# A change to a kernel

A Trainium2 kernel in Tile for eight cores. Each change is traced through the code before it is run; then its result is given, and at the end why.

## The inputs

From the reference program:

~~~python
D_MODEL = 1024
BATCH = 1
SEQ = 512
DEPTH = 2
GRID_W = 64
HEAD_DIM = 64
EPS = 1e-6
NA_HEADS = 6
NA_WIN_H = 8
NA_WIN_W = 16
A_WIDTH = NA_HEADS * HEAD_DIM
MLA_HEADS = 6
MLA_Q_RANK = 256
MLA_KV_RANK = 128
MLA_NOPE = 64
MLA_ROPE = 32
MLA_QK = MLA_NOPE + MLA_ROPE
MLA_V = 64
B_WIDTH = MLA_HEADS * MLA_V
ROPE_THETA = 10000.0
Q_BLOCK = 128
CONV_GROUPS = 4
CONV_CH = CONV_GROUPS * HEAD_DIM
CONV_W = 3
C_WIDTH = CONV_CH
D_MIX = A_WIDTH + B_WIDTH + C_WIDTH
IN_SIZES = (A_WIDTH, A_WIDTH, A_WIDTH, MLA_Q_RANK, MLA_KV_RANK, MLA_ROPE, C_WIDTH, C_WIDTH, C_WIDTH)
IN_COLS = sum(IN_SIZES)
N_EXPERTS = 16
EXPERT_FF = 1024
CAPACITY_FACTOR = 2
kernel_name = 'hybrid_natten_mla_shortconv_ec_moe'
_drawn_inputs = setup_float32
def setup_float32(seed: int = 0) -> dict:
    key = jax.random.key(0)
    ks = jax.random.split(key, 22)
    f32 = jnp.float32
    def nrm(k, shape, scale):
        return jax.random.normal(k, shape, f32) * scale
    def gain(k, shape):
        return 1.0 + 0.05 * jax.random.normal(k, shape, f32)
    res_scale = (2 * DEPTH) ** -0.5
    return {
        'x': nrm(ks[0], (BATCH, SEQ, D_MODEL), 1.0),
        'norm_mix': gain(ks[1], (DEPTH, D_MODEL)),
        'w_in': nrm(ks[2], (DEPTH, D_MODEL, IN_COLS), D_MODEL ** -0.5),
        'q_norm_a': gain(ks[3], (DEPTH, HEAD_DIM)),
        'k_norm_a': gain(ks[4], (DEPTH, HEAD_DIM)),
        'rpb': nrm(ks[5], (DEPTH, NA_HEADS, 2 * NA_WIN_H - 1, 2 * NA_WIN_W - 1), 0.1),
        'cq_norm': gain(ks[6], (DEPTH, MLA_Q_RANK)),
        'w_uq': nrm(ks[7], (DEPTH, MLA_Q_RANK, MLA_HEADS * MLA_QK), MLA_Q_RANK ** -0.5),
        'ckv_norm': gain(ks[8], (DEPTH, MLA_KV_RANK)),
        'w_ukv': nrm(ks[9], (DEPTH, MLA_KV_RANK, MLA_HEADS * (MLA_NOPE + MLA_V)), MLA_KV_RANK ** -0.5),
        'q_norm_b': gain(ks[10], (DEPTH, MLA_QK)),
        'k_norm_b': gain(ks[11], (DEPTH, MLA_QK)),
        'conv_w': nrm(ks[12], (DEPTH, CONV_W, CONV_CH), CONV_W ** -0.5),
        'out_norm': gain(ks[13], (DEPTH, D_MIX)),
        'w_out': nrm(ks[14], (DEPTH, D_MIX, D_MODEL), D_MIX ** -0.5 * res_scale),
        'norm_ffn': gain(ks[15], (DEPTH, D_MODEL)),
        'w_router': nrm(ks[16], (DEPTH, D_MODEL, N_EXPERTS), D_MODEL ** -0.5),
        'b_router': nrm(ks[17], (DEPTH, N_EXPERTS), 0.01),
        'w_gate': nrm(ks[18], (DEPTH, N_EXPERTS, D_MODEL, EXPERT_FF), D_MODEL ** -0.5),
        'w_up': nrm(ks[19], (DEPTH, N_EXPERTS, D_MODEL, EXPERT_FF), D_MODEL ** -0.5),
        'w_down': nrm(ks[20], (DEPTH, N_EXPERTS, EXPERT_FF, D_MODEL), EXPERT_FF ** -0.5),
    }
def setup_float32(seed=0):
    import zlib
    import numpy as np
    out = dict(_drawn_inputs(seed))
    spreads = {}
    factors = {'b_router': 22.387}
    for name, (base, spread) in spreads.items():
        noise = np.random.default_rng([zlib.crc32(name.encode()), seed]).standard_normal(out[name].shape)
        drawn = base * np.exp(spread * noise) if base else spread * noise
        out[name] = jnp.asarray(drawn.astype(out[name].dtype))
    for name, factor in factors.items():
        out[name] = (out[name] * factor).astype(out[name].dtype)
    return out
def setup_inputs():
    return {k: jnp.asarray(v).astype(jnp.bfloat16) for k, v in setup_float32(0).items()}
~~~

## The kernel

This version passes the check below. Parts that the changes do not touch are left out, as marked.

~~~python
import ml_dtypes
import numpy as np
import concourse.bass as bass
from concourse import mybir
F32 = mybir.dt.float32
BF = mybir.dt.bfloat16
ALU = mybir.AluOpType
AF = mybir.ActivationFunctionType
AX = mybir.AxisListType
ALL = ("core_a", "core_b", "hbm")
GROUPS = [list(range(8))]
NEG = -30000.0
EPS = 1e-6
NRING = 13
def input_shard_spec():
    s = (None, ALL, None, None)
    return {"w_gate": s, "w_up": s, "w_down": s, "conv_w": (None, None, ALL)}
def _consts():
    bfd = ml_dtypes.bfloat16
    p = np.arange(128)
    hi, lo = p // 64, p % 64
    ident = np.eye(128, dtype=np.float32)
    iota = np.broadcast_to(np.arange(64, dtype=np.float32), (128, 64))
    cl, r = lo // 8, lo % 8
    krsel = np.zeros((128, 64), np.float32)
    for i in range(32):
        krsel[i, i] = 1.0
        krsel[(i + 16) % 32, 32 + i] = 1.0
    cbf = np.concatenate([ident, iota, krsel], axis=1).astype(bfd)
    oneh = np.zeros((8, 248), np.float32)
    for rr in range(8):
        oneh[7 - rr, 120 + rr] = 1.0
    J = (lo[:, None] == lo[None, :]).astype(np.float32)
    M0 = J * (hi[:, None] == 0)
    M1 = J * (hi[:, None] == 1)
    BO = (hi[:, None] == hi[None, :]).astype(np.float32)
    I2 = (lo[:, None] == np.arange(64)[None, :]).astype(np.float32)
    R = np.arange(8)
    idx = (r[None, :64] * 64 + R[:, None] * 8 + cl[None, :64]).astype(np.float32)
    idxrow = np.broadcast_to(idx.reshape(1, 512), (128, 512))
    idxcol = idx[:, lo].T
    nn = np.where(hi == 0, 256.0, 128.0)[:, None]
    one = np.ones((128, 1))
    eps = np.concatenate([nn * EPS, np.sqrt(nn), one * EPS, one * 64 * EPS, one * 96 * EPS, one * 256 * EPS, one * 384 * EPS, one], axis=1)
    cf = np.concatenate([J, eps, BO, M0, M1, I2, np.ones((128, 128)), idxcol], axis=1).astype(np.float32)
    inv = 10000.0 ** (-np.arange(16, dtype=np.float32) / 16)
    T = np.arange(4)[None, :] * 128 + p[:, None]
    s = (T % 8) * 64 + T // 8
    ang = s[:, :, None].astype(np.float32) * inv[None, None, :]
    co, si = np.cos(ang), np.sin(ang)
    rot = np.concatenate([co, co, -si, si], axis=2).astype(np.float32)
    c = np.arange(4)[None, :] * 16 + p[:, None] // 8
    st = np.clip(c - 8, 0, 48)
    kc = np.arange(4)[:, None] * 16 - 8 + np.arange(32)[None, :]
    ok = (kc[None] >= st[:, :, None]) & (kc[None] < st[:, :, None] + 16)
    mask = np.repeat(np.where(ok, 0.0, NEG), 8, axis=2)
    return cbf, cf, oneh.astype(bfd), rot, mask.astype(bfd), idxrow.astype(np.float32).copy()
def bc(ap, n):
    return ap.unsqueeze(len(ap.shape)).to_broadcast(list(ap.shape) + [n])
def kernel(tc, ins, outs):
    nc = tc.nc
    V, A, G, T, SP = nc.vector, nc.scalar, nc.gpsimd, nc.tensor, nc.sync
    cbf_np, cf_np, oneh_np, rot_np, mask_np, idxrow_np = _consts()
    cbf_d = nc.inline_tensor(cbf_np, "cbf_c")
    cf_d = nc.inline_tensor(cf_np, "cf_c")
    oneh_d = nc.inline_tensor(oneh_np, "oneh_c")
    rot_d = nc.inline_tensor(rot_np, "rot_c")
    mask_d = nc.inline_tensor(mask_np, "mask_c")
    idxrow_d = nc.inline_tensor(idxrow_np, "idxrow_c")
    pid = nc.partition_id()
    hd = pid % 6
    cvD = [nc.dram_tensor(f"cvD{l}", [8, 32, 64], BF) for l in range(2)]
    def dap(name, off, dims):
        return bass.AP(ins[name], off, dims)
    def sync_dep(a, b):
        tc.add_manual_dep(a.ins, b.ins.name, mybir.DependencyInfo(mybir.DependencyClass.Sync, mybir.DependencyReason.DATA), reason="pace")
    with tc.sbuf_pool(name="sb", bufs=1) as sb, tc.sbuf_pool(name="wk", bufs=2) as wk, tc.sbuf_pool(name="f2p", bufs=4) as f2p, tc.sbuf_pool(name="rg", bufs=NRING) as rg, tc.psum_pool(name="pp", bufs=8) as pp:
        def ps(dt=F32):
            return pp.tile([128, 512 if dt == F32 else 1024], dt, name="ps", tag="ps")
        def f2(name):
            return f2p.tile([128, 512], F32, name=name, tag="f2")
        stream = []
        def wdma(out, in_):
            d = SP.dma_start(out=out, in_=in_)
            stream.append(d)
            if len(stream) > 3:
                sync_dep(d, stream[-4])
            return d
        ring = {}
# ... lines 90 to 95 left out
        def load_unit(u):
            w = rg.tile([128, 8, 512], BF, name="ring", tag="ring")
# ... lines 98 to 123 left out
            return ds
        def prefetch(n, gate=None):
            for _ in range(n):
                if nxt[0] < len(units):
                    ds = load_unit(units[nxt[0]])
                    if gate is not None:
                        for d in ds[:4]:
                            sync_dep(d, gate)
                        gate = None
                    nxt[0] += 1
        A.preload_act_table_set("natural_log_exp_and_others")
        xb = sb.tile([128, 512], BF, name="xb")
        xv = ins["x"][0].rearrange("(r n c) (h f) -> n h c r f", r=8, n=8, c=8, h=2)
        A.dma_start(out=xb[0:64, :], in_=xv[bass.ds(pid, 1), 0].squeeze(0))
        xd = SP.dma_start(out=xb[64:128, :], in_=xv[bass.ds(pid, 1), 1].squeeze(0))
        cf = sb.tile([128, cf_np.shape[1]], F32, name="cf")
        grow = sb.tile([128, 2, 2, 512], BF, name="grow")
        cbf = sb.tile([128, cbf_np.shape[1]], BF, name="cbf")
        A.dma_start(out=cf[:, 0:136], in_=cf_d[:, 0:136])
        for h in range(2):
            gd = A.dma_start(out=grow[h * 64:(h + 1) * 64, 0], in_=dap("norm_mix", h * 512, [[0, 64], [1024, 2], [1, 512]]))
        A.dma_start(out=cbf[:], in_=cbf_d[:, :])
        prefetch(1)
        prefetch(1, gd)
        prm = sb.tile([32, 128], BF, name="prm")
        G.memset(prm[:], 0.0)
        G.dma_start(out=prm[0:4, :], in_=ins["cq_norm"][:, :].rearrange("l (h p) -> (l h) p", p=128))
        G.dma_start(out=prm[4:6, :], in_=ins["ckv_norm"][:, :])
        wuq_b = sb.tile([128, 2, 2, 96], BF, name="wuq_b")
        for l in range(2):
            G.dma_start(out=wuq_b[:, l], in_=ins["w_uq"][l].rearrange("(k p) c -> p k c", p=128)[:, :, bass.ds(hd * 96, 96)])
        wukv = sb.tile([128, 2, 128], BF, name="wukv")
        G.dma_start(out=wukv[:], in_=ins["w_ukv"][:, :, bass.ds(hd * 128, 128)].rearrange("l p c -> p l c"))
        G.dma_start(out=prm[6:8, 0:64], in_=ins["q_norm_a"][:, :])
        G.dma_start(out=prm[8:10, 0:64], in_=ins["k_norm_a"][:, :])
        G.dma_start(out=prm[10:12, 0:96], in_=ins["q_norm_b"][:, :])
        G.dma_start(out=prm[12:14, 0:96], in_=ins["k_norm_b"][:, :])
        G.dma_start(out=prm[14:20, 0:32], in_=ins["conv_w"][:, :, :].rearrange("l t c -> (l t) c"))
        G.dma_start(out=prm[20:24, :], in_=dap("out_norm", 768, [[1024, 2], [128, 2], [1, 128]]))
        prg = sb.tile([12, 128], BF, name="prg")
# ... lines 164 to 166 left out
        SP.dma_start(out=cf[:, 136:], in_=cf_d[:, 136:])
        rot = f2("rot")
        SP.dma_start(out=rot[:, 0:256].rearrange("p (b c) -> p b c", b=4), in_=rot_d[:, :, :])
        ropg = sb.tile([128, 2, 2, 32], BF, name="ropg")
        for i, nm in enumerate(("q_norm_b", "k_norm_b")):
            SP.dma_start(out=ropg[:, i], in_=dap(nm, 64, [[0, 128], [96, 2], [1, 32]]))
        w16 = sb.tile([8, 2, 6, 248], BF, name="w16", tag="bigB")
        for l in range(2):
            SP.dma_start(out=w16[:, l], in_=dap("rpb", l * 2790, [[31, 8], [465, 6], [1, 248]]))
        oneh = sb.tile([8, 248], BF, name="oneh")
        SP.dma_start(out=oneh[:], in_=oneh_d[:, :])
        mask = sb.tile([128, 4, 256], BF, name="mask", tag="Sm")
        SP.dma_start(out=mask[:], in_=mask_d[:, :, :])
        brow = sb.tile([128, 2, 16], BF, name="brow")
        wr = sb.tile([128, 2, 8, 16], BF, name="wr")
        idxrow = f2("idxrow")
        def late_params(gate):
            d = SP.dma_start(out=brow[:], in_=dap("b_router", 0, [[0, 128], [16, 2], [1, 16]]))
            sync_dep(d, gate)
            for l in range(2):
                SP.dma_start(out=wr[:, l], in_=ins["w_router"][l].rearrange("(k p) e -> p k e", p=128))
            for h in range(2):
                SP.dma_start(out=grow[h * 64:(h + 1) * 64, 1], in_=dap("norm_ffn", h * 512, [[0, 64], [1024, 2], [1, 512]]))
            SP.dma_start(out=idxrow[:], in_=idxrow_d[:, :])
        J = cf[:, 0:128]
        neps, sqn, e1, e64, e96, e256, e384, ec1 = (cf[:, 128 + i:129 + i] for i in range(8))
        BO = cf[:, 136:264]
        M = [cf[:, 264:392], cf[:, 392:520]]
# ... lines 195 to 197 left out
        ident = cbf[:, 0:128]
        iota = cbf[:, 128:192]
        krsel = cbf[0:32, 192:256]
        x = sb.tile([128, 512], F32, name="x")
        V.tensor_copy(x[:], xb[:])
        def allgather(out_ap, in_ap, pat, key="repeat"):
            with tc.collective(replica_groups=GROUPS, shared_outs=[out_ap], sems=1) as cc:
                inc = cc.remote_dma_broadcast_einops(out_ap, in_ap, remote_sem=cc.sems[0], **{key: pat})
                cc.wait_inc(cc.sems[0], inc if isinstance(inc, int) else 16, acquire=[out_ap])
        def rsq(out, in_, bias, scale=1.0):
            A.activation(out, in_, AF.Ln, bias=bias, scale=scale)
            A.activation(out, out, AF.Exp, scale=-0.5)
        def norm(gi, l):
            junk = wk.tile([128, 512], BF, name="junk", tag="junk")
            ss = wk.tile([128, 1], F32, name="ss", tag="ss")
            A.activation(junk[:], x[:], AF.Square, scale=1.0 / 32.0, accum_out=ss[:])
            p = ps()
            T.matmul(p[:, 0:1], lhsT=J, rhs=ss[:], start=True, stop=True)
            r = wk.tile([128, 1], F32, name="r", tag="r")
            rsq(r[:], p[:, 0:1], e1)
            hn = sb.tile([128, 512], BF, name="hn", tag="hn")
            V.scalar_tensor_tensor(out=hn[:], in0=x[:], scalar=r[:], in1=grow[:, gi, l, :], op0=ALU.mult, op1=ALU.mult)
            pt = ps(BF)
            for c in range(4):
                T.transpose(pt[:, c * 128:(c + 1) * 128], hn[:, c * 128:(c + 1) * 128], ident)
            hT = sb.tile([128, 4, 128], BF, name="hT", tag="hT")
            V.tensor_copy(hT[:].rearrange("p c t -> p (c t)"), pt[:, 0:512])
            return hn, hT
        def softmax(S, n, lsum, j):
            nm = wk.tile([128, 1], F32, name="nm", tag="nm")
            V.tensor_reduce(out=nm[:], in_=S[:, 0:n], axis=AX.X, op=ALU.max, negate=True)
            P = wk.tile([128, 512], BF, name="P", tag="P")
            A.activation(P[:, 0:n], S[:, 0:n], AF.Exp, bias=nm[:], accum_out=lsum[:, j:j + 1])
            return P
        X = sb.tile([128, 256], BF, name="Xc")
        G.memset(X[64:128, 0:128], 0.0)
        kTa = sb.tile([64, 640], BF, name="kTa")
        G.memset(kTa[:, 0:64], 0.0)
        G.memset(kTa[:, 576:640], 0.0)
        vx = sb.tile([128, 4, 64], BF, name="vx")
        G.memset(vx[0:64, 3], 0.0)
        G.memset(vx[64:128, 0], 0.0)
        up = sb.tile([32, 528], BF, name="up")
        G.memset(up[:, 0:1], 0.0)
        G.memset(up[:, 527:528], 0.0)
        pc = sb.tile([128, 32], F32, name="pc")
        pg = sb.tile([128, 12], F32, name="pg")
        gka = sb.tile([64, 2], F32, name="gka")
        gkb = sb.tile([96, 2], F32, name="gkb")
        gcv = sb.tile([128, 4], F32, name="gcv")
        dgw = sb.tile([32, 6, 32], BF, name="dgw")
        rope = sb.tile([128, 2, 2, 4, 64], F32, name="rope")
        wuq = sb.tile([128, 2, 2, 128], BF, name="wuq")
        w16t = sb.tile([8, 2, 47, 8], BF, name="w16t")
        biasM = sb.tile([128, 2, 4, 256], BF, name="biasM")
        tau = sb.tile([128, 8, 512], BF, name="tau")
        def derive():
            pt = ps(BF)
            T.transpose(pt[:, 0:32], prm[:], ident[0:32, 0:32])
            T.transpose(pt[:, 32:44], prg[:], ident[0:12, 0:12])
            V.tensor_copy(pc[:], pt[:, 0:32])
            V.tensor_scalar(out=pg[:], in0=pt[:, 32:44], scalar1=384.0 ** 0.5, scalar2=None, op0=ALU.mult)
            for l in range(2):
                for k in range(2):
                    for (o0, o1, i0, i1) in ((0, 96, 0, 96), (96, 112, 80, 96), (112, 128, 64, 80)):
                        V.tensor_scalar(out=wuq[:, l, k, o0:o1], in0=wuq_b[:, l, k, i0:i1], scalar1=pc[:, 2 * l + k:2 * l + k + 1], scalar2=None, op0=ALU.mult)
                V.tensor_scalar(out=wukv[:, l], in0=wukv[:, l], scalar1=pc[:, 4 + l:5 + l], scalar2=None, op0=ALU.mult)
            V.tensor_tensor(out=gka[:], in0=pc[0:64, 6:8], in1=pc[0:64, 8:10], op=ALU.mult)
            V.tensor_scalar(out=gka[:], in0=gka[:], scalar1=8.0, scalar2=None, op0=ALU.mult)
            V.memset(gkb[:], 96.0 ** 0.5)
            V.tensor_tensor(out=gkb[0:64, :], in0=pc[0:64, 10:12], in1=pc[0:64, 12:14], op=ALU.mult)
            V.tensor_scalar(out=gkb[0:64, :], in0=gkb[0:64, :], scalar1=96.0 ** 0.5, scalar2=None, op0=ALU.mult)
            V.tensor_scalar(out=gcv[:], in0=pc[:, 20:24], scalar1=16.0, scalar2=None, op0=ALU.mult)
            for t in range(6):
                V.tensor_scalar(out=dgw[:, t], in0=ident[0:32, 0:32], scalar1=pc[0:32, 14 + t:15 + t], scalar2=None, op0=ALU.mult)
            rv = rot[:, 0:256].rearrange("p (b c) -> p b c", b=4)
            for l in range(2):
                for i in range(2):
                    for o0, o1, i0, i1 in ((0, 32, 0, 32), (32, 48, 16, 32), (48, 64, 0, 16)):
                        G.tensor_tensor(out=rope[:, i, l, :, o0:o1], in0=rv[:, :, o0:o1], in1=ropg[:, i, l, i0:i1].unsqueeze(1).to_broadcast([128, 4, i1 - i0]), op=ALU.mult)
            V.memset(w16t[:], 0.0)
        def derive_bias(l):
            V.tensor_copy(w16t[:, l, 8:39], w16[:, l, bass.ds(hd, 1), :].squeeze(1).rearrange("p (k o) -> p o k", k=8))
            pb = ps()
            for c in range(16):
                T.matmul(pb[:, 0:256], lhsT=oneh[:, 120 - 8 * c:248 - 8 * c], rhs=w16t[:, l, 15 - c:47 - c, :].rearrange("p o k -> p (o k)"), start=(c == 0), stop=(c == 15))
            V.tensor_tensor(out=biasM[:, l], in0=mask[:], in1=pb[:, 0:256].unsqueeze(1).to_broadcast([128, 4, 256]), op=ALU.add)
        def derive_tau():
            for R in range(8):
                V.tensor_scalar(out=tau[:, R, :], in0=idxrow[:], scalar1=idxcol[:, R:R + 1], scalar2=-1e-36, op0=ALU.is_lt, op1=ALU.mult)
        for l in range(2):
            wl, wn = ring["lat", l], ring["na", l]
            hn, hT = norm(0, l)
            agT = sb.tile([128, 8, 4, 128], BF, name="agT", tag="bigA")
            allgather(agT[:].rearrange("p r c t -> p r (c t)"), hT[:].rearrange("p c t -> p (c t)"), "R p f -> S p R f")
            def hk(k):
                return hT[:, k % 4, (k // 4) * 64:(k // 4) * 64 + 64]
            def ak(R, k):
                return agT[:, R, k % 4, (k // 4) * 64:(k // 4) * 64 + 64]
            P3 = ps()
            for k in range(8):
                T.matmul(P3[0:64, 0:256], lhsT=hk(k), rhs=wl[:, k, 0:256], start=(k == 0), stop=(k == 7))
                T.matmul(P3[64:128, 128:288], lhsT=hk(k), rhs=wl[:, k, 256:416], start=(k == 0), stop=(k == 7))
            st = wk.tile([128, 1], F32, name="st", tag="st")
            junk = wk.tile([128, 512], BF, name="junk", tag="junk")
            A.activation(junk[0:64, 0:256], P3[0:64, 0:256], AF.Square, accum_out=st[0:64, :])
            A.activation(junk[64:128, 0:128], P3[64:128, 128:256], AF.Square, accum_out=st[64:128, :])
            V.tensor_copy(X[64:128, 0:32], P3[64:128, 256:288])
            rc_ = wk.tile([128, 1], F32, name="rc_", tag="rc_")
# ... lines 307 to 312 left out
            cT = sb.tile([128, 256], BF, name="cT", tag="cT")
            V.tensor_copy(cT[:], pt[:, 0:256])
            agL = sb.tile([128, 8, 2, 128], BF, name="agL", tag="agL")
# ... lines 316 to 318 left out
            PA, PV = ps(), ps()
# ... lines 320 to 327 left out
            sqa = f2("sqa")
            A.activation(sqa[:], PA[:], AF.Square)
            ssa = wk.tile([128, 8], F32, name="ssa", tag="ssa")
            V.tensor_reduce(out=ssa[:], in_=sqa[:].rearrange("p (j c) -> p j c", j=8), axis=AX.X, op=ALU.add)
            ra_ = wk.tile([128, 8], F32, name="ra_", tag="ra_")
            rsq(ra_[:], ssa[:], e64)
            ah = sb.tile([128, 8, 64], BF, name="ah", tag="ah")
            V.tensor_tensor(out=ah[:], in0=PA[:].rearrange("p (j c) -> p j c", j=8), in1=bc(ra_[:], 64), op=ALU.mult)
            PQ, PK = ps(), ps()
            for b in range(4):
                for k in range(2):
                    for g in range(2):
                        T.matmul(PQ[g * 64:g * 64 + 64, b * 128:b * 128 + 128], lhsT=agL[:, 2 * b + g, k, 0:64], rhs=wuq[:, l, k, :], start=(k == 0), stop=(k == 1))
                for g in range(2):
                    o = slice(g * 64, g * 64 + 64)
                    gate = T.matmul(PK[o, b * 128:b * 128 + 64], lhsT=agL[:, 2 * b + g, 1, 64:128], rhs=wukv[:, l, 0:64], start=True, stop=True)
                    T.matmul(PV[o, b * 128 + 64:b * 128 + 128], lhsT=agL[:, 2 * b + g, 1, 64:128], rhs=wukv[:, l, 64:128], start=True, stop=True)
                    T.matmul(PK[o, b * 128 + 64:b * 128 + 128], lhsT=agL[0:32, 2 * b + g, 0, 64:128], rhs=krsel, start=True, stop=True)
            if l == 0:
                late_params(gate)
                derive_bias(0)
            prefetch(5, gate)
            pta = ps(BF)
            for b in range(4):
                for i in range(2):
                    T.transpose(pta[0:64, i * 512 + b * 128:i * 512 + b * 128 + 128], ah[:, 2 * b + i, :], ident)
            qTa = sb.tile([64, 512], BF, name="qTa", tag="qTa")
            A.activation(kTa[:, 64:576], pta[0:64, 512:1024], AF.Copy, scale=gka[:, l:l + 1])
            V.tensor_copy(qTa[:], pta[0:64, 0:512])
            SA = [ps(), ps()]
# ... lines 358 to 361 left out
            PC = ps()
# ... lines 363 to 365 left out
            vN = sb.tile([128, 4, 2, 64], BF, name="vN", tag="vN")
# ... lines 367 to 369 left out
            qk = sb.tile([128, 2, 4, 96], BF, name="qk", tag="qk")
            rp = f2("rp")
            rpv = rp[:].rearrange("p (i b c) -> p i b c", i=2, b=4)
            ssb = wk.tile([128, 8], F32, name="ssb", tag="ssb")
# ... lines 374 to 380 left out
            rb = wk.tile([128, 8], F32, name="rb", tag="rb")
# ... lines 382 to 393 left out
            qTb = sb.tile([96, 512], BF, name="qTb", tag="qTb")
            kTb = sb.tile([96, 512], BF, name="kTb", tag="kTb")
            A.activation(kTb[:], ptb[0:96, 512:1024], AF.Copy, scale=gkb[:, l:l + 1])
            V.tensor_copy(qTb[:], ptb[0:96, 0:512])
            lsum = wk.tile([128, 8], F32, name="lsum", tag="lsum")
            O = ps()
            SM = [None] * 4
            def smla(b):
                SM[b] = ps()
                T.matmul(SM[b][:, :], lhsT=qTb[:, b * 128:b * 128 + 128], rhs=kTb[:], start=True, stop=True)
            smla(0)
            smla(1)
            nma = wk.tile([128, 4], F32, name="nma", tag="nma")
            for i in range(2):
                V.tensor_reduce(out=nma[:, 2 * i:2 * i + 2], in_=SA[i][:].rearrange("p (b k) -> p b k", b=2), axis=AX.X, op=ALU.max, negate=True)
            for b in range(4):
                P = wk.tile([128, 256], BF, name="Pa", tag="Pa")
# ... lines 411 to 415 left out
                PT = wk.tile([128, 2, 128], BF, name="PTa", tag="PTa")
# ... lines 417 to 427 left out
            PY = ps()
            for t in range(3):
                T.matmul(PY[0:32, :], lhsT=dgw[:, 3 * l + t, :], rhs=up[:, 8 * t:8 * t + 512], start=(t == 0), stop=(t == 2))
            yb = sb.tile([32, 512], BF, name="yb", tag="yb")
            V.tensor_tensor(out=yb[:], in0=PY[0:32, :], in1=bcs[0:32, :], op=ALU.mult)
            allgather(cvD[l][:, :, :], yb[:].rearrange("p (s f) -> p s f", s=8), "R p S f -> S R p f", key="rearrange")
            yv = sb.tile([128, 2, 64], BF, name="yv", tag="yv")
            SP.dma_start(out=yv[:], in_=cvD[l][:, :, :].rearrange("(h j) p f -> (j p) h f", h=2))
            for b in range(4):
                P = softmax(SM[b], 512, lsum, 2 * b + 1)
# ... lines 438 to 440 left out
                PT = wk.tile([128, 4, 128], BF, name="PT", tag="PT")
# ... lines 442 to 447 left out
            linv = wk.tile([128, 8], F32, name="linv", tag="linv")
            V.reciprocal(out=linv[:], in_=lsum[:])
            o = sb.tile([128, 4, 128], BF, name="o", tag="o")
            V.tensor_tensor(out=o[:].rearrange("p b (i c) -> p (b i) c", i=2), in0=O[:].rearrange("p (j c) -> p j c", j=8), in1=bc(linv[:], 64), op=ALU.mult)
            pt = ps(BF)
            for b in range(4):
                T.transpose(pt[:, b * 128:b * 128 + 128], o[:, b, :], ident)
            oT = sb.tile([128, 8, 64], BF, name="oT", tag="oT")
            V.tensor_copy(oT[:].rearrange("p s t -> p (s t)"), pt[:, 0:512])
            rcO = sb.tile([128, 8, 64], BF, name="rcO", tag="rcO")
            allgather(rcO[:], oT[:], "R p S f -> S p R f", key="rearrange")
            ysq = wk.tile([128, 2, 64], F32, name="ysq", tag="ysq")
            G.tensor_tensor(out=ysq[:], in0=yv[:], in1=yv[:], op=ALU.mult)
# ... lines 461 to 463 left out
            rcv = wk.tile([128, 64], F32, name="rcv", tag="rcv")
            rsq(rcv[:], pcv[:, 0:64], e256)
            yT = sb.tile([128, 2, 64], BF, name="yT", tag="yT")
            for h in range(2):
                V.scalar_tensor_tensor(out=yT[:, h, :], in0=yv[:, h, :], scalar=gcv[:, 2 * l + h:2 * l + h + 1], in1=rcv[:], op0=ALU.mult, op1=ALU.mult)
            if l == 0:
                derive_bias(1)
                derive_tau()
            sqo = f2("sqo")
            sqov = sqo[:, 0:384].rearrange("p (r t) -> p r t", r=6)
            gate = A.activation(sqov, rcO[:, 0:6, :], AF.Square)
            po = ps()
            for R in range(6):
                T.matmul(po[:, 0:64], lhsT=BO, rhs=sqov[:, R, :], start=(R == 0), stop=(R == 5))
            ro = wk.tile([128, 64], F32, name="ro", tag="ro")
            rsq(ro[:], po[:, 0:64], e384)
            mO = sb.tile([128, 6, 64], BF, name="mO", tag="mO")
            og = f2("og")
            ogv = og[:, 0:384].rearrange("p (r t) -> p r t", r=6)
            V.tensor_tensor(out=ogv, in0=rcO[:, 0:6, :], in1=bc(pg[:, 6 * l:6 * l + 6], 64), op=ALU.mult)
            V.tensor_tensor(out=mO[:], in0=ogv, in1=ro[:].unsqueeze(1).to_broadcast([128, 6, 64]), op=ALU.mult)
            prefetch(2, gate)
            wo = [ring["out", l, dh] for dh in range(2)]
            Y = ps()
            chunks = [(yT[:, h, :], 6 + h) for h in range(2)] + [(mO[:, R, :], R) for R in range(6)]
            for i, (lt, kk) in enumerate(chunks):
                for dh in range(2):
                    T.matmul(Y[dh * 64:dh * 64 + 64, :], lhsT=lt, rhs=wo[dh][:, kk, :], start=(i == 0), stop=(i == 7))
            V.tensor_tensor(out=x[:], in0=x[:], in1=Y[:], op=ALU.add)
            hn, hT = norm(1, l)
            L = ps()
            for d in range(2):
                for k in range(8):
                    T.matmul(L[d * 64:d * 64 + 64, 0:16], lhsT=hk(k), rhs=wr[:, l, k, :], start=(k == 0), stop=(k == 7))
            lg = wk.tile([128, 16], F32, name="lg", tag="lg")
            V.tensor_tensor(out=lg[:], in0=L[:, 0:16], in1=brow[:, l, :], op=ALU.add)
            nm = wk.tile([128, 1], F32, name="nm", tag="nm")
            V.tensor_reduce(out=nm[:], in_=lg[:], axis=AX.X, op=ALU.max, negate=True)
            ex = wk.tile([128, 8, 2], F32, name="ex", tag="ex")
            es = wk.tile([128, 1], F32, name="es", tag="es")
            A.activation(ex[:].rearrange("p s e -> p (s e)"), lg[:], AF.Exp, bias=nm[:], accum_out=es[:])
            rs = wk.tile([128, 1], F32, name="rs", tag="rs")
            V.reciprocal(out=rs[:], in_=es[:])
            affp = sb.tile([128, 8], F32, name="affp", tag="affp")
            for e in range(2):
                V.tensor_scalar(out=affp[e * 64:e * 64 + 64, :], in0=ex[e * 64:e * 64 + 64, :, e], scalar1=rs[e * 64:e * 64 + 64, :], scalar2=None, op0=ALU.mult)
            acol = sb.tile([128, 8], F32, name="acol", tag="acol")
            allgather(acol[:], affp[:], "R p S -> S p R", key="rearrange")
            agH = sb.tile([128, 8, 512], BF, name="agH", tag="bigB")
            allgather(agH[:], hn[:], "R p f -> S p R f")
            dgf = f2("dg")
            dg = dgf[:].rearrange("p (r t) -> p r t", r=8)
            gate = V.tensor_tensor(out=dg, in0=I2.unsqueeze(1).to_broadcast([128, 8, 64]), in1=bc(acol[:], 64), op=ALU.mult)
            A2 = ps()
            T.matmul(A2[:, :], lhsT=BO, rhs=dgf[:], start=True, stop=True)
            rk = sb.tile([128, 16], F32, name="rk", tag="rk")
            G.tensor_copy(rk[:, 8:16], acol[:])
            for R in range(8):
                junk = wk.tile([128, 512], BF, name="junk", tag="junk")
                rkop = V.scalar_tensor_tensor(out=junk[:], in0=A2[:, :], scalar=acol[:, R:R + 1], in1=tau[:, R, :], op0=ALU.subtract, op1=ALU.is_gt, accum_out=rk[:, R:R + 1])
                if R == 4:
                    gate = rkop
            prefetch(10, gate)
            D = ps()
            for e in range(2):
                T.matmul(D[:, e * 16:e * 16 + 16], lhsT=M[e], rhs=rk[:], start=True, stop=True)
            Ds = sb.tile([128, 2, 16], F32, name="Ds", tag="Ds")
            V.tensor_copy(Ds[:].rearrange("p e r -> p (e r)"), D[:, 0:32])
            Sm = sb.tile([128, 8, 2, 64], BF, name="Sm", tag="Sm")
            for e in range(2):
                V.tensor_tensor(out=Sm[:, :, e, :], in0=iota.unsqueeze(1).to_broadcast([128, 8, 64]), in1=bc(Ds[:, e, 0:8], 64), op=ALU.is_equal)
            abf = sb.tile([128, 8, 2], BF, name="abf", tag="abf")
            G.tensor_copy(abf[:].rearrange("p r e -> p e r"), Ds[:, :, 8:16])
            xsT = sb.tile([128, 8, 128], BF, name="xsT", tag="xsT")
            for dh in range(2):
                Gp = ps()
                for c in range(4):
                    for R in range(8):
                        T.matmul(Gp[:, c * 128:c * 128 + 128], lhsT=agH[dh * 64:dh * 64 + 64, R, c * 128:c * 128 + 128], rhs=Sm[dh * 64:dh * 64 + 64, R].rearrange("p e s -> p (e s)"), start=(R == 0), stop=(R == 7))
                if dh:
                    V.tensor_copy(xsT[:, 4:8, :].rearrange("p c t -> p (c t)"), Gp[:, :])
                else:
                    A.copy(xsT[:, 0:4, :].rearrange("p c t -> p (c t)"), Gp[:, :])
            Hgu = {}
            for nm_ in ("w_gate", "w_up"):
                for e in range(2):
                    H = Hgu[nm_, e] = ps()
# ... lines 551 to 555 left out
            for e in range(2):
# ... lines 557 to 561 left out
                h_ = wk.tile([128, 8, 64], BF, name="hTe", tag="hTe")
# ... lines 563 to 567 left out
            STm = sb.tile([128, 8, 64], BF, name="STm", tag="STm")
            A.copy(STm[:].rearrange("p r t -> p (r t)"), pt[:, 0:512])
            gp = ps()
            for R in range(8):
                T.matmul(gp[:, 0:2], lhsT=Sm[0:64, R].rearrange("p e s -> p (e s)"), rhs=abf[0:64, R, :], start=(R == 0), stop=(R == 7))
            gc = sb.tile([128, 1], F32, name="gc", tag="gc")
            for e in range(2):
                V.tensor_scalar(out=gc[e * 64:e * 64 + 64, :], in0=gp[e * 64:e * 64 + 64, e:e + 1], scalar1=1.0, scalar2=None, op0=ALU.mult)
            ysg = sb.tile([128, 1024], BF, name="ysg", tag="ysg")
            for dh in range(2):
                Yp = ps()
                for f in range(8):
                    for e in range(2):
                        T.matmul(Yp[e * 64:e * 64 + 64, :], lhsT=hTe[e][:, f, :], rhs=ring["w_down", l, e, dh][:, f, :], start=(f == 0), stop=(f == 7))
                if dh:
                    V.tensor_scalar(out=ysg[:, 512:1024], in0=Yp[:, :], scalar1=gc[:], scalar2=None, op0=ALU.mult)
                else:
                    A.activation(ysg[:, 0:512], Yp[:, :], AF.Copy, scale=gc[:])
            cs = sb.tile([128, 8, 512], BF, name="cs", tag="bigA")
            for S in range(8):
                C = ps()
                for dh in range(2):
                    T.matmul(C[dh * 64:dh * 64 + 64, :], lhsT=STm[:, S, :], rhs=ysg[:, dh * 512:dh * 512 + 512], start=True, stop=True)
                if S % 2:
                    V.tensor_copy(cs[:, S, :], C[:, :])
                else:
                    A.copy(cs[:, S, :], C[:, :])
            rc = sb.tile([128, 8, 512], BF, name="rc", tag="bigB")
            allgather(rc[:], cs[:], "R p S f -> S p R f", key="rearrange")
            Xp = ps()
            for R in range(8):
                gate = T.matmul(Xp[:, :], lhsT=ident, rhs=rc[:, R, :], start=(R == 0), stop=(R == 7))
            if l == 0:
                V.tensor_tensor(out=x[:], in0=x[:], in1=Xp[:, :], op=ALU.add)
            else:
                V.tensor_tensor(out=xb[:], in0=x[:], in1=Xp[:, :], op=ALU.add)
        fin = sb.tile([128, 8, 512], BF, name="fin", tag="bigA")
        allgather(fin[:], xb[:], "R p f -> S p R f")
        ov = outs[0][0].rearrange("(r n c) (h f) -> h c n r f", r=8, n=8, c=8, h=2)
        for h in range(2):
            for c in range(8):
                eng = (SP, A)[c % 2]
                eng.dma_start(out=ov[h, c].rearrange("n r f -> r n f"), in_=fin[h * 64 + c * 8:h * 64 + c * 8 + 8])
~~~

## The check

Each version is built for the chip and then run in the instruction-level simulator with its race detector on. The run must end, and the outputs must be finite and agree with the reference within bounds. A version can fail by a data race, a semaphore race, a deadlock, NaN or inf, wrong values, a read of memory that it has not written, or a refusal by the build. The simulator fills memory that was never written with NaN and refuses most reads of bytes that still belong to an earlier tile. Tile gives a tile its slot at its first write; tiles of one tag take their slots in the order in which the code first writes them, while other ready work may be reordered; a deadlock over slots is found when the kernel is built.

## Change 1, to the kernel above

~~~diff
--- before.py
+++ after.py
@@ -59,7 +59,7 @@
     return ap.unsqueeze(len(ap.shape)).to_broadcast(list(ap.shape) + [n])
 def kernel(tc, ins, outs):
     nc = tc.nc
-    V, A, G, T, SP = nc.vector, nc.scalar, nc.gpsimd, nc.tensor, nc.sync
+    V, A, G, SP = nc.vector, nc.scalar, nc.gpsimd, nc.sync
     cbf_np, cf_np, oneh_np, rot_np, mask_np, idxrow_np = _consts()
     cbf_d = nc.inline_tensor(cbf_np, "cbf_c")
     cf_d = nc.inline_tensor(cf_np, "cf_c")
@@ -74,7 +74,7 @@
         return bass.AP(ins[name], off, dims)
     def sync_dep(a, b):
         tc.add_manual_dep(a.ins, b.ins.name, mybir.DependencyInfo(mybir.DependencyClass.Sync, mybir.DependencyReason.DATA), reason="pace")
-    with tc.sbuf_pool(name="sb", bufs=1) as sb, tc.sbuf_pool(name="wk", bufs=2) as wk, tc.sbuf_pool(name="f2p", bufs=4) as f2p, tc.sbuf_pool(name="rg", bufs=NRING) as rg, tc.psum_pool(name="pp", bufs=8) as pp:
+    with tc.sbuf_pool(name="sb", bufs=1) as sb, tc.sbuf_pool(name="wk", bufs=2) as wk, tc.sbuf_pool(name="f2p", bufs=4) as f2p, tc.sbuf_pool(name="rg", bufs=NRING) as rg, tc.psum_pool(name="pp", bufs=7) as pp, tc.psum_pool(name="pw", bufs=1) as pw:
         def ps(dt=F32):
             return pp.tile([128, 512 if dt == F32 else 1024], dt, name="ps", tag="ps")
         def f2(name):
@@ -134,15 +134,15 @@
         A.preload_act_table_set("natural_log_exp_and_others")
         xb = sb.tile([128, 512], BF, name="xb")
         xv = ins["x"][0].rearrange("(r n c) (h f) -> n h c r f", r=8, n=8, c=8, h=2)
-        A.dma_start(out=xb[0:64, :], in_=xv[bass.ds(pid, 1), 0].squeeze(0))
-        xd = SP.dma_start(out=xb[64:128, :], in_=xv[bass.ds(pid, 1), 1].squeeze(0))
         cf = sb.tile([128, cf_np.shape[1]], F32, name="cf")
         grow = sb.tile([128, 2, 2, 512], BF, name="grow")
         cbf = sb.tile([128, cbf_np.shape[1]], BF, name="cbf")
         A.dma_start(out=cf[:, 0:136], in_=cf_d[:, 0:136])
+        A.dma_start(out=xb[0:64, :], in_=xv[bass.ds(pid, 1), 0].squeeze(0))
         for h in range(2):
-            gd = A.dma_start(out=grow[h * 64:(h + 1) * 64, 0], in_=dap("norm_mix", h * 512, [[0, 64], [1024, 2], [1, 512]]))
-        A.dma_start(out=cbf[:], in_=cbf_d[:, :])
+            gd = SP.dma_start(out=grow[h * 64:(h + 1) * 64, 0], in_=dap("norm_mix", h * 512, [[0, 64], [1024, 2], [1, 512]]))
+        SP.dma_start(out=xb[64:128, :], in_=xv[bass.ds(pid, 1), 1].squeeze(0))
+        gd = A.dma_start(out=cbf[:], in_=cbf_d[:, :])
         prefetch(1)
         prefetch(1, gd)
         prm = sb.tile([32, 128], BF, name="prm")
@@ -207,12 +207,39 @@
         def rsq(out, in_, bias, scale=1.0):
             A.activation(out, in_, AF.Ln, bias=bias, scale=scale)
             A.activation(out, out, AF.Exp, scale=-0.5)
+        wps = pw.tile([128, 512], F32, name="warm")
+        lastpe = [None]
+        class PE:
+            @staticmethod
+            def matmul(*a, **k):
+                lastpe[0] = nc.tensor.matmul(*a, **k)
+                return lastpe[0]
+            @staticmethod
+            def transpose(*a, **k):
+                lastpe[0] = nc.tensor.transpose(*a, **k)
+                return lastpe[0]
+        T = PE
+        def warm(n, after=None):
+            with tc.issue_after(lastpe[0].ins):
+                for i in range(n):
+                    w = nc.tensor.matmul(wps[:], lhsT=ident, rhs=grow[:, 0].rearrange("p l f -> p (l f)")[:, 0:512], start=True, stop=True)
+                    if after is not None and i == 0:
+                        sync_dep(w, after)
+            lastpe[0] = w
         def norm(gi, l):
             junk = wk.tile([128, 512], BF, name="junk", tag="junk")
             ss = wk.tile([128, 1], F32, name="ss", tag="ss")
-            A.activation(junk[:], x[:], AF.Square, scale=1.0 / 32.0, accum_out=ss[:])
+            for h in range(2):
+                o = slice(h * 64, h * 64 + 64)
+                if gi == 1 or l == 0:
+                    o = slice(0, 128)
+                    if h:
+                        break
+                A.activation(junk[o, :], x[o, :], AF.Square, scale=1.0 / 32.0, accum_out=ss[o, :])
             p = ps()
             T.matmul(p[:, 0:1], lhsT=J, rhs=ss[:], start=True, stop=True)
+            if gi or l:
+                warm(5)
             r = wk.tile([128, 1], F32, name="r", tag="r")
             rsq(r[:], p[:, 0:1], e1)
             hn = sb.tile([128, 512], BF, name="hn", tag="hn")
@@ -222,6 +249,7 @@
                 T.transpose(pt[:, c * 128:(c + 1) * 128], hn[:, c * 128:(c + 1) * 128], ident)
             hT = sb.tile([128, 4, 128], BF, name="hT", tag="hT")
             V.tensor_copy(hT[:].rearrange("p c t -> p (c t)"), pt[:, 0:512])
+            warm(2)
             return hn, hT
         def softmax(S, n, lsum, j):
             nm = wk.tile([128, 1], F32, name="nm", tag="nm")
@@ -249,6 +277,7 @@
         rope = sb.tile([128, 2, 2, 4, 64], F32, name="rope")
         wuq = sb.tile([128, 2, 2, 128], BF, name="wuq")
         w16t = sb.tile([8, 2, 47, 8], BF, name="w16t")
+        V.memset(w16t[:], 0.0)
         biasM = sb.tile([128, 2, 4, 256], BF, name="biasM")
         tau = sb.tile([128, 8, 512], BF, name="tau")
         def derive():
@@ -275,7 +304,6 @@
                 for i in range(2):
                     for o0, o1, i0, i1 in ((0, 32, 0, 32), (32, 48, 16, 32), (48, 64, 0, 16)):
                         G.tensor_tensor(out=rope[:, i, l, :, o0:o1], in0=rv[:, :, o0:o1], in1=ropg[:, i, l, i0:i1].unsqueeze(1).to_broadcast([128, 4, i1 - i0]), op=ALU.mult)
-            V.memset(w16t[:], 0.0)
         def derive_bias(l):
             V.tensor_copy(w16t[:, l, 8:39], w16[:, l, bass.ds(hd, 1), :].squeeze(1).rearrange("p (k o) -> p o k", k=8))
             pb = ps()
@@ -298,6 +326,11 @@
             for k in range(8):
                 T.matmul(P3[0:64, 0:256], lhsT=hk(k), rhs=wl[:, k, 0:256], start=(k == 0), stop=(k == 7))
                 T.matmul(P3[64:128, 128:288], lhsT=hk(k), rhs=wl[:, k, 256:416], start=(k == 0), stop=(k == 7))
+            if l == 0:
+                derive_bias(0)
+                derive_bias(1)
+            else:
+                warm(6)
             st = wk.tile([128, 1], F32, name="st", tag="st")
             junk = wk.tile([128, 512], BF, name="junk", tag="junk")
             A.activation(junk[0:64, 0:256], P3[0:64, 0:256], AF.Square, accum_out=st[0:64, :])
@@ -334,19 +367,20 @@
             ah = sb.tile([128, 8, 64], BF, name="ah", tag="ah")
             V.tensor_tensor(out=ah[:], in0=PA[:].rearrange("p (j c) -> p j c", j=8), in1=bc(ra_[:], 64), op=ALU.mult)
             PQ, PK = ps(), ps()
+            gate = None
             for b in range(4):
                 for k in range(2):
                     for g in range(2):
                         T.matmul(PQ[g * 64:g * 64 + 64, b * 128:b * 128 + 128], lhsT=agL[:, 2 * b + g, k, 0:64], rhs=wuq[:, l, k, :], start=(k == 0), stop=(k == 1))
                 for g in range(2):
                     o = slice(g * 64, g * 64 + 64)
-                    gate = T.matmul(PK[o, b * 128:b * 128 + 64], lhsT=agL[:, 2 * b + g, 1, 64:128], rhs=wukv[:, l, 0:64], start=True, stop=True)
+                    gk = T.matmul(PK[o, b * 128:b * 128 + 64], lhsT=agL[:, 2 * b + g, 1, 64:128], rhs=wukv[:, l, 0:64], start=True, stop=True)
+                    gate = gate or gk
                     T.matmul(PV[o, b * 128 + 64:b * 128 + 128], lhsT=agL[:, 2 * b + g, 1, 64:128], rhs=wukv[:, l, 64:128], start=True, stop=True)
                     T.matmul(PK[o, b * 128 + 64:b * 128 + 128], lhsT=agL[0:32, 2 * b + g, 0, 64:128], rhs=krsel, start=True, stop=True)
             if l == 0:
                 late_params(gate)
-                derive_bias(0)
-            prefetch(5, gate)
+            prefetch(6, gate)
             pta = ps(BF)
             for b in range(4):
                 for i in range(2):
@@ -454,6 +488,7 @@
                 T.transpose(pt[:, b * 128:b * 128 + 128], o[:, b, :], ident)
             oT = sb.tile([128, 8, 64], BF, name="oT", tag="oT")
             V.tensor_copy(oT[:].rearrange("p s t -> p (s t)"), pt[:, 0:512])
+            warm(10)
             rcO = sb.tile([128, 8, 64], BF, name="rcO", tag="rcO")
             allgather(rcO[:], oT[:], "R p S f -> S p R f", key="rearrange")
             ysq = wk.tile([128, 2, 64], F32, name="ysq", tag="ysq")
@@ -466,15 +501,13 @@
             yT = sb.tile([128, 2, 64], BF, name="yT", tag="yT")
             for h in range(2):
                 V.scalar_tensor_tensor(out=yT[:, h, :], in0=yv[:, h, :], scalar=gcv[:, 2 * l + h:2 * l + h + 1], in1=rcv[:], op0=ALU.mult, op1=ALU.mult)
-            if l == 0:
-                derive_bias(1)
-                derive_tau()
             sqo = f2("sqo")
             sqov = sqo[:, 0:384].rearrange("p (r t) -> p r t", r=6)
             gate = A.activation(sqov, rcO[:, 0:6, :], AF.Square)
             po = ps()
             for R in range(6):
                 T.matmul(po[:, 0:64], lhsT=BO, rhs=sqov[:, R, :], start=(R == 0), stop=(R == 5))
+            warm(4)
             ro = wk.tile([128, 64], F32, name="ro", tag="ro")
             rsq(ro[:], po[:, 0:64], e384)
             mO = sb.tile([128, 6, 64], BF, name="mO", tag="mO")
@@ -482,7 +515,7 @@
             ogv = og[:, 0:384].rearrange("p (r t) -> p r t", r=6)
             V.tensor_tensor(out=ogv, in0=rcO[:, 0:6, :], in1=bc(pg[:, 6 * l:6 * l + 6], 64), op=ALU.mult)
             V.tensor_tensor(out=mO[:], in0=ogv, in1=ro[:].unsqueeze(1).to_broadcast([128, 6, 64]), op=ALU.mult)
-            prefetch(2, gate)
+            prefetch(4, gate)
             wo = [ring["out", l, dh] for dh in range(2)]
             Y = ps()
             chunks = [(yT[:, h, :], 6 + h) for h in range(2)] + [(mO[:, R, :], R) for R in range(6)]
@@ -490,11 +523,15 @@
                 for dh in range(2):
                     T.matmul(Y[dh * 64:dh * 64 + 64, :], lhsT=lt, rhs=wo[dh][:, kk, :], start=(i == 0), stop=(i == 7))
             V.tensor_tensor(out=x[:], in0=x[:], in1=Y[:], op=ALU.add)
+            warm(5)
+            if l == 0:
+                derive_tau()
             hn, hT = norm(1, l)
             L = ps()
             for d in range(2):
                 for k in range(8):
                     T.matmul(L[d * 64:d * 64 + 64, 0:16], lhsT=hk(k), rhs=wr[:, l, k, :], start=(k == 0), stop=(k == 7))
+            warm(10)
             lg = wk.tile([128, 16], F32, name="lg", tag="lg")
             V.tensor_tensor(out=lg[:], in0=L[:, 0:16], in1=brow[:, l, :], op=ALU.add)
             nm = wk.tile([128, 1], F32, name="nm", tag="nm")
@@ -516,24 +553,35 @@
             gate = V.tensor_tensor(out=dg, in0=I2.unsqueeze(1).to_broadcast([128, 8, 64]), in1=bc(acol[:], 64), op=ALU.mult)
             A2 = ps()
             T.matmul(A2[:, :], lhsT=BO, rhs=dgf[:], start=True, stop=True)
-            rk = sb.tile([128, 16], F32, name="rk", tag="rk")
-            G.tensor_copy(rk[:, 8:16], acol[:])
+            rk = sb.tile([128, 2, 8], F32, name="rk", tag="rk")
+            G.tensor_copy(rk[:, :, 4:8], acol[:].rearrange("p (h r) -> p h r", h=2))
+            D = ps()
+            Ds = sb.tile([128, 2, 2, 8], F32, name="Ds", tag="Ds")
+            Sm = sb.tile([128, 8, 2, 64], BF, name="Sm", tag="Sm")
             for R in range(8):
                 junk = wk.tile([128, 512], BF, name="junk", tag="junk")
-                rkop = V.scalar_tensor_tensor(out=junk[:], in0=A2[:, :], scalar=acol[:, R:R + 1], in1=tau[:, R, :], op0=ALU.subtract, op1=ALU.is_gt, accum_out=rk[:, R:R + 1])
+                rkop = V.scalar_tensor_tensor(out=junk[:], in0=A2[:, :], scalar=acol[:, R:R + 1], in1=tau[:, R, :], op0=ALU.subtract, op1=ALU.is_gt, accum_out=rk[:, R // 4, R % 4:R % 4 + 1])
+                if R in (0, 2, 4, 6):
+                    warm(3, rkop)
                 if R == 4:
                     gate = rkop
+                if R % 4 == 3:
+                    h = R // 4
+                    for e in range(2):
+                        T.matmul(D[:, h * 16 + e * 8:h * 16 + e * 8 + 8], lhsT=M[e], rhs=rk[:, h, :], start=True, stop=True)
+                    (V.tensor_copy if h else A.copy)(Ds[:, h].rearrange("p e r -> p (e r)"), D[:, h * 16:h * 16 + 16])
+                    if h:
+                        V.tensor_tensor(out=Sm[:, 4:8], in0=iota.unsqueeze(1).unsqueeze(1).to_broadcast([128, 4, 2, 64]), in1=bc(Ds[:, h, :, 0:4].rearrange("p e r -> p r e"), 64), op=ALU.is_equal)
+                    else:
+                        sd = sb.tile([128, 4, 2, 64], BF, name="sd", tag="sd")
+                        for i in range(4):
+                            for e in range(2):
+                                A.activation(sd[:, i, e, :], iota, AF.Abs, scale=-1.0, bias=Ds[:, 0, e, i:i + 1])
+                        A.activation(Sm[:, 0:4], sd[:], AF.Relu, scale=-1.0, bias=ec1)
+            warm(5)
             prefetch(10, gate)
-            D = ps()
-            for e in range(2):
-                T.matmul(D[:, e * 16:e * 16 + 16], lhsT=M[e], rhs=rk[:], start=True, stop=True)
-            Ds = sb.tile([128, 2, 16], F32, name="Ds", tag="Ds")
-            V.tensor_copy(Ds[:].rearrange("p e r -> p (e r)"), D[:, 0:32])
-            Sm = sb.tile([128, 8, 2, 64], BF, name="Sm", tag="Sm")
-            for e in range(2):
-                V.tensor_tensor(out=Sm[:, :, e, :], in0=iota.unsqueeze(1).to_broadcast([128, 8, 64]), in1=bc(Ds[:, e, 0:8], 64), op=ALU.is_equal)
             abf = sb.tile([128, 8, 2], BF, name="abf", tag="abf")
-            G.tensor_copy(abf[:].rearrange("p r e -> p e r"), Ds[:, :, 8:16])
+            G.tensor_copy(abf[:].rearrange("p (h r) e -> p h e r", h=2), Ds[:, :, :, 4:8])
             xsT = sb.tile([128, 8, 128], BF, name="xsT", tag="xsT")
             for dh in range(2):
                 Gp = ps()
@@ -574,33 +622,41 @@
             for e in range(2):
                 V.tensor_scalar(out=gc[e * 64:e * 64 + 64, :], in0=gp[e * 64:e * 64 + 64, e:e + 1], scalar1=1.0, scalar2=None, op0=ALU.mult)
             ysg = sb.tile([128, 1024], BF, name="ysg", tag="ysg")
+            cs = sb.tile([128, 8, 512], BF, name="cs", tag="bigA")
+            rc = sb.tile([128, 8, 512], BF, name="rc", tag="bigB")
+            Yp = [ps(), ps()]
+            def down(dh, f0, f1):
+                for f in range(f0, f1):
+                    for e in range(2):
+                        T.matmul(Yp[dh][e * 64:e * 64 + 64, :], lhsT=hTe[e][:, f, :], rhs=ring["w_down", l, e, dh][:, f, :], start=(f == 0), stop=(f == 7))
+            def combine(dh):
+                o = slice(dh * 64, dh * 64 + 64)
+                for S2 in range(4):
+                    C = ps()
+                    for g in range(2):
+                        T.matmul(C[g * 64:g * 64 + 64, :], lhsT=STm[:, 2 * S2 + g, :], rhs=ysg[:, dh * 512:dh * 512 + 512], start=True, stop=True)
+                    A.copy(cs[o, 2 * S2, :], C[0:64, :])
+                    last = V.tensor_copy(cs[o, 2 * S2 + 1, :], C[64:128, :])
+                allgather(rc[o], cs[o], "R p S f -> S p R f", key="rearrange")
+                return last
+            down(0, 0, 8)
+            A.activation(ysg[:, 0:512], Yp[0][:, :], AF.Copy, scale=gc[:])
+            down(1, 0, 4)
+            combine(0)
+            down(1, 4, 8)
+            V.tensor_scalar(out=ysg[:, 512:1024], in0=Yp[1][:, :], scalar1=gc[:], scalar2=None, op0=ALU.mult)
+            last = combine(1)
+            warm(6, last)
+            Xp = ps()
             for dh in range(2):
-                Yp = ps()
-                for f in range(8):
-                    for e in range(2):
-                        T.matmul(Yp[e * 64:e * 64 + 64, :], lhsT=hTe[e][:, f, :], rhs=ring["w_down", l, e, dh][:, f, :], start=(f == 0), stop=(f == 7))
-                if dh:
-                    V.tensor_scalar(out=ysg[:, 512:1024], in0=Yp[:, :], scalar1=gc[:], scalar2=None, op0=ALU.mult)
-                else:
-                    A.activation(ysg[:, 0:512], Yp[:, :], AF.Copy, scale=gc[:])
-            cs = sb.tile([128, 8, 512], BF, name="cs", tag="bigA")
-            for S in range(8):
-                C = ps()
-                for dh in range(2):
-                    T.matmul(C[dh * 64:dh * 64 + 64, :], lhsT=STm[:, S, :], rhs=ysg[:, dh * 512:dh * 512 + 512], start=True, stop=True)
-                if S % 2:
-                    V.tensor_copy(cs[:, S, :], C[:, :])
-                else:
-                    A.copy(cs[:, S, :], C[:, :])
-            rc = sb.tile([128, 8, 512], BF, name="rc", tag="bigB")
-            allgather(rc[:], cs[:], "R p S f -> S p R f", key="rearrange")
-            Xp = ps()
-            for R in range(8):
-                gate = T.matmul(Xp[:, :], lhsT=ident, rhs=rc[:, R, :], start=(R == 0), stop=(R == 7))
-            if l == 0:
-                V.tensor_tensor(out=x[:], in0=x[:], in1=Xp[:, :], op=ALU.add)
-            else:
-                V.tensor_tensor(out=xb[:], in0=x[:], in1=Xp[:, :], op=ALU.add)
+                o = slice(dh * 64, dh * 64 + 64)
+                for R in range(8):
+                    T.matmul(Xp[o, :], lhsT=ident[o, o], rhs=rc[o, R, :], start=(R == 0), stop=(R == 7))
+                dst = x if l == 0 else xb
+                V.tensor_tensor(out=dst[o, :], in0=x[o, :], in1=Xp[o, :], op=ALU.add)
+                if dh == 0:
+                    warm(3)
+            warm(4)
         fin = sb.tile([128, 8, 512], BF, name="fin", tag="bigA")
         allgather(fin[:], xb[:], "R p f -> S p R f")
         ov = outs[0][0].rearrange("(r n c) (h f) -> h c n r f", r=8, n=8, c=8, h=2)
~~~

### Trace

1. The hunks in order.
- `T` leaves the engine tuple. `pp` drops to 7 banks and `pw` takes 1.
- The first loads are reordered: `cf`, `xb` low and `cbf` on A; `grow` and `xb` high on SP. `xd` goes, and `gd` becomes the `cbf` load.
- `wps`, `PE` and `warm` are added. `norm` squares `x` by halves for `norm(0, 1)`.
- The `w16t` memset moves out of `derive`. Both `derive_bias` calls move behind P3.
- `gate` becomes the first PK matmul. Prefetch counts go 5→6 and 2→4. `derive_tau` moves behind Y.
- `rk`, `D`, `Ds` and `Sm` are split by R halves, with new tile `sd` (tag sd). `abf` is re-indexed.
- The down projection, combine, gather and final add are split by `dh`. `warm` calls are scattered throughout.

2. PSUM space. One `[128,512]` F32 tile or one `[128,1024]` BF tile is 2048 bytes, one bank. 7 + 1 = 8 banks, which fits. Do 7 slots deadlock? PA is read by the `sqa` activation and by `ah`, and pta's transposes read `ah`, so PA is free before pta is written; PV, PQ, PK, pta, SA0, SA1 and PC then make 7. pta is freed by `A.activation(kTa...)` and `V.tensor_copy(qTa...)`. None of these readers needs PC, so PC gets a slot. Later, PC, SA0, SA1, SM0, SM1, one transpose tile and O are 7; SM2 and SM3 are requested in left-out lines. In the tail, Yp0, Yp1 and the C tiles fit, and each C is freed by its two copies. No cycle shows.

3. First use of `T`. It is now a local assigned at `T = PE`. The first printed matmul is in `norm`, called later; `derive` and `derive_bias` are closures also called later. `PE` offers `matmul` and `transpose`, the only two methods printed. `lastpe[0]` is None until a wrapped call: in `norm(0,0)`, `warm(5)` is skipped, and `warm(2)` follows a matmul and four transposes.

4. `warm` operands: `lhsT=ident` 128×128 BF, `rhs` the first 512 BF elements of `grow[:, 0]`, output one full bank. `cbf` and `grow[:,0]` are loaded before `hn` and its transposes use them. `late_params` writes `grow[...,1]`, other bytes. `wps` has only TensorE writers, all full-array, so queue order suffices: the Trainium skill says matmuls complete in program order. The NoSync edge points to an already traced instruction, and the `after` edge to an already traced V instruction. No back edge arises.

5. Initial loads. Each tile half still has one writer: `xb[0:64]` on A, `xb[64:128]` on SP, `grow` twice on SP. `prefetch(1, gd)` waits for the `cbf` load, which waits on nothing. `xd` has no printed reader.

6. Bias move. Who zeroes `w16t` before `w16t[:, l, 8:39]` is copied? `V.memset(w16t[:], 0.0)` in the setup. For c=0 the read is rows 15..46 and for c=15 rows 0..31, all zeroed or copied. `w16`, `oneh` and `mask` are loaded by SP in setup. Both calls precede `agH` (bigB) and `Sm`, so the slots of `w16` and `mask` are released earlier than before. P3 is a separate bank, with its groups already stopped.

7. `derive_tau` later. Tag f2, first writes as printed: rot, sqa, idxrow, rp, then sqo, og, dg. If these were all and the 4 slots passed in turn, sqo would take rot's and og sqa's. Could a left-out f2 tile make og need idxrow's slot while its reader `derive_tau` comes later? `derive_tau` needs only `idxrow` and `idxcol`, so it is ready work that may be scheduled ahead. `tau` is written before the rank loop. No deadlock.

8. Ring. The unit list is partly left out (load_unit); with lat, na, two out, and twelve expert blocks per layer it would be 16, 32 in all. Traced counts: 2, 8, 12, 22, 28, 32. Index 21 needs index 8's slot, an expert block used in layer 0. Index 31 would need index 18, an `out` block of layer 1, read by the Y matmuls traced just after `prefetch(4, gate)`. Do those matmuls need a load queued behind index 31? Their own weights are indices 18 and 19, and `yv` is loaded earlier. So Y runs, the slot frees, and the load follows.

9. Rank halves. R=0 writes `rk[:,0,0]`, R=3 `rk[:,0,3]`, R=4 `rk[:,1,0]`, R=7 `rk[:,1,3]`. G fills columns 4..7 from `acol` viewed as (2,4). At R=3, h=0, D columns 0..7 (e=0) and 8..15 (e=1) are written; at R=7 columns 16..31. Does the second half's `start=True` destroy the first? It clears bits, not data, each D matmul is a lone group, and Tile serializes the A read against later TensorE writes to that bank. Each half of `Ds` is filled before its `Sm` part.

10. The Sm arithmetic. The V half compares `[128,4,2,64]` operands, `Ds[:,1,:,0:4]` rearranged to (r,e): right order. The A half computes |Ds − iota|, then Relu(1 − sd). Ranks are integer counts; bf16 rounding of larger differences never brings a nonzero integer below 1, so the result is exactly 1 or 0. `ec1` is column 135, the eighth of `eps`, equal to one and inside the 0:136 load. The Trainium skill states that abs and relu are fillers in every table set. `abf` (h,e,r) reads `Ds[:,:,:,4:8]`, matching.

11. SBUF growth is `sd`: 4·2·64·2 = 1024 bytes. `rk` and `Ds` keep 64 and 128 bytes. The total cannot be formed, since some tiles are left out; the ring alone is 13·8192 = 106496.

12. Combine. S2=0: C rows 0..63 are S=0 and rows 64..127 are S=1, copied to `cs[o,0]` and `cs[o,1]`. S2=3 gives S=6 and 7. For dh=1, g=0 the copy goes from partitions 0..63 to 64..127. Operands carry their own start address with one channel count, and both starts are quadrant boundaries. A and V both read C, serialized by bank. `down(1,0,4)` leaves a group open only in Yp[1], which no other matmul clears until `down(1,4,8)`.

13. Gather halves. `rc[o]` and `cs[o]` are `[64,8,512]` and the pattern is unchanged. The second half's copies write `cs[64:128]` while the first transfer reads `cs[0:64]`: disjoint. Each call makes its own collective with its own `cc.sems[0]`, so the counts do not mix. `rc` takes bigB after `agH`'s readers, the Gp matmuls, which lie upstream of `ysg`.

14. Final add. dh=0 uses array rows 0..63 into `Xp[0:64]`, dh=1 rows 64..127 into `Xp[64:128]`, one bank. Do different row tiles overlap there? Between them V reads `Xp[0:64]`. Tile serializes that read after the dh=0 matmuls and the dh=1 matmuls after the read. The quadrants also differ, so `start` at dh=1 leaves dh=0 alone. `ident[64:128,64:128]` is an identity, and `rc[o]` and the output start at 64.

15. `norm(0,1)` squares `x[0:64]` then `x[64:128]` into `ss` halves; J's matmul reads both after they are written. Other cases run once over 128 and break. In layer 1 both halves of `xb` are written before `fin`'s gather.

16. Weighing. No certain fault appears. The riskiest new access is the two-row-tile accumulation in `Xp`, closed by the `V.tensor_tensor(out=dst[o, :]...)` read between the halves. Left over are seven PSUM slots across the left-out attention lines, the unformed SBUF total with 1 KiB more, and the half-tile collectives. The expectation is a pass, with deadlock or a build refusal the likeliest alternatives.

Verdict before the run: it passes the check (chance of passing: 77 in 100).

### Result

The version passed the check.

## Why change 1 passed

A near version read memory that it had not written, or went out of bounds:

~~~text
concourse.bass_interp.WorkerFailure: Worker process crashed during simulation: 1 (exit code 1), 2 (exit code 1), 4 (exit code 1), 5 (exit code 1), 6 (exit code 1), 7 (exit code 1), 8 (exit code 1)
Worker 1 raised RuntimeError: Attempt to read data for sbuf tensor w16t_198 (id: 37) accessed memory that's partially uninitialized
(The other workers' errors are in this exception's `raised`, and on stderr.)
~~~

From that version to this one:

~~~diff
--- before.py
+++ after.py
@@ -278,4 +278,5 @@
         wuq = sb.tile([128, 2, 2, 128], BF, name="wuq")
         w16t = sb.tile([8, 2, 47, 8], BF, name="w16t")
+        V.memset(w16t[:], 0.0)
         biasM = sb.tile([128, 2, 4, 256], BF, name="biasM")
         tau = sb.tile([128, 8, 512], BF, name="tau")
@@ -304,5 +305,4 @@
                     for o0, o1, i0, i1 in ((0, 32, 0, 32), (32, 48, 16, 32), (48, 64, 0, 16)):
                         G.tensor_tensor(out=rope[:, i, l, :, o0:o1], in0=rv[:, :, o0:o1], in1=ropg[:, i, l, i0:i1].unsqueeze(1).to_broadcast([128, 4, i1 - i0]), op=ALU.mult)
-            V.memset(w16t[:], 0.0)
         def derive_bias(l):
             V.tensor_copy(w16t[:, l, 8:39], w16[:, l, bass.ds(hd, 1), :].squeeze(1).rearrange("p (k o) -> p o k", k=8))
~~~

The place most easily broken is `w16t`. Change 1 moves `derive_bias(0)` and `derive_bias(1)` to directly behind the P3 matmuls. Each copies only `w16t[:, l, 8:39]`, while the matmuls read `w16t[:, l, 15 - c:47 - c, :]`: rows 15 to 46 at c=0 and rows 0 to 31 at c=15. Rows 0 to 7 and 39 to 46 therefore get their values only from `V.memset(w16t[:], 0.0)`, which here stands in the setup, right after the tile is made and ahead of every call.

The near version kept that memset at the end of `derive`. Its message names `w16t_198` as "partially uninitialized": rows 8 to 38 had been copied, the border had not been zeroed. So the memset came, in traced order, after the early bias matmuls. No printed line calls `derive()`, and every left-out line after its definition stands behind those matmuls, so the call can only lie behind them. Had the late memset come before them, the border would have been zero.

In the earlier kernel `derive_bias(0)` stood after the PQ and PK matmuls; the PQ matmuls read `wuq`, whose only printed writer is `derive`, so `derive` had to be called already. The deciding rule, that never-written bytes may as a rule not be read, comes from the check and the message.

On a chip. No chip run of this version is shown, and a pass in the simulator leaves that open.

The trace in hindsight. The forecast was right. Step 6 decided it: it asked who zeroes `w16t`, gave rows 15 to 46 and 0 to 31, and named the setup memset. It did not say why the old place inside `derive` would fail.

Recounted: the ring is 13·8192 = 106496 bytes (104 KiB), `sd` is 1024 bytes, prefetch totals 2, 8, 12, 22, 28, 32 agree.

Steps 2, 7, 8 and 11 leaned on left-out lines: attention PSUM tiles, further f2 tiles, the unit list, the SBUF total. The pass settles, for build and simulator, the doubts over seven PSUM slots, space and the half-tile collectives.

To carry over. When a helper's call is moved earlier, list every byte it reads and check that the write of each, a zeroed border included, is traced before the new call and not inside another helper called later.
